# Trunk layer: windowed pooling mixer, then gated convolutional feed-forward block

A Trainium2 kernel in Tile, and a series of changes to it. Each change is traced through the code, then its result is given.

The kernel takes eight blocks of 128 rows through a staggered loop: `mixer_norm`, `mixer_window` and `mixer_out` scale banded window matrices by each row's reciprocal root mean square, multiply them with the rows on the TensorEngine and add the projected result back to `x`. `ffn_operand` then normalises and transposes each block into `n2f` and the first of the split operands `nops`. The two feed-forward products run as seven half-size products per block, each operand split into a high and a low float32r part, with a three-tap convolution and a Silu gate between them and the gated rows kept in DRAM. Most buffers are tagged slots that successive tiles share: a tile takes its slot at its first write and waits until an earlier tile's accesses have finished, and reads are ordered behind writes of the same tile.

## The inputs

The reference program's inputs, by name, type and shape:

~~~text
x: float32 [1, 1024, 1024]
norm_mix_g: float32 [1, 1024]
norm_ffn_g: float32 [1, 1024]
pool_w: float32 [1, 4, 256, 256]
pool_b: float32 [1, 1024]
pool_scale: float32 [1, 1024]
s5_lam_re: float32 [0, 64, 64]
s5_lam_im: float32 [0, 64, 64]
s5_log_dt: float32 [0, 64]
s5_b_re: float32 [0, 64, 64, 16]
s5_b_im: float32 [0, 64, 64, 16]
s5_c_re: float32 [0, 64, 16, 64]
s5_c_im: float32 [0, 64, 16, 64]
s5_d: float32 [0, 1024]
s5_w_out: float32 [0, 1024, 2048]
s5_b_out: float32 [0, 2048]
lru_w_in: float32 [0, 1024, 2048]
lru_conv_w: float32 [0, 4, 1024]
lru_conv_b: float32 [0, 1024]
lru_w_a: float32 [0, 4, 256, 256]
lru_b_a: float32 [0, 1024]
lru_w_x: float32 [0, 4, 256, 256]
lru_b_x: float32 [0, 1024]
lru_lam: float32 [0, 1024]
lru_w_out: float32 [0, 1024, 1024]
sb_w_qkv: float32 [0, 1024, 3072]
sb_q_g: float32 [0, 64]
sb_k_g: float32 [0, 64]
sb_w_o: float32 [0, 1024, 1024]
ffn_w_in: float32 [1, 1024, 5632]
ffn_conv_w: float32 [1, 3, 5632]
ffn_conv_b: float32 [1, 5632]
ffn_w_out: float32 [1, 2816, 1024]
~~~

## The kernel

This version passes the check below.

~~~python
from contextlib import ExitStack
import concourse.bass as bass
import concourse.tile as tile
from concourse import mybir
from concourse._compat import with_exitstack
F32 = mybir.dt.float32
F32R = mybir.dt.float32r
BF16 = mybir.dt.bfloat16
AF = mybir.ActivationFunctionType
ALU = mybir.AluOpType
PSUM = bass.MemoryType.PSUM
P = 128
S = 1024
D = 1024
F = 2816
NS = S // P
NK = D // P
NF = F // P
NG = 4
GRP = D // NG
WINDOWS = (2, 4, 8, 16)
HALO = 16
EPS = 1e-6
CW, CB, GM = 0, 3 * 2 * NF, 4 * 2 * NF
GF = GM + NK
NPAR = GF + NK
FAC = P
B0 = FAC + 2 * NG * HALO
BD = B0 + NG * P
NOPS_A = 3
ACT_GAIN = 7
NH = 512
NP2 = NF // 2
@with_exitstack
def trunk_kernel(ctx: ExitStack, tc: tile.TileContext, x, consts, par, rows, pool_w, w_in, w_out, out):
    nc = tc.nc
    const = ctx.enter_context(tc.tile_pool(name="const", bufs=1))
    dram = ctx.enter_context(tc.tile_pool(name="dram", bufs=1, space=bass.MemoryType.DRAM))
    ps_x = ctx.enter_context(tc.tile_pool(name="ps_x", bufs=2, space=PSUM))
    nop_a = ctx.enter_context(tc.tile_pool(name="nop_a", bufs=1))
    work = ctx.enter_context(tc.tile_pool(name="work", bufs=1))
    mid = ExitStack()
    n2_pool = mid.enter_context(tc.tile_pool(name="n2_pool", bufs=1))
    pre = ExitStack()
    pp = pre.enter_context(tc.tile_pool(name="pre", bufs=1, side="right"))
    ps_p = pre.enter_context(tc.tile_pool(name="ps_p", bufs=3, space=PSUM))
    def bank2(name):
        return ps_p.tile([P, 2 * NH], F32, tag="ps", name=name)
    def raw_tile(name):
        return work.tile([P, 2, D], F32, tag="raw", name=name, bufs=2)
    def hl_tile(name):
        return work.tile([P, 2, NH], F32R, tag="hl", name=name, bufs=7)
    def split(src, name):
        t = hl_tile(name)
        nc.scalar.activation(t[:, 0, :], src, AF.Copy)
        nc.vector.tensor_tensor(t[:, 1, :], src, t[:, 0, :].bitcast(F32), ALU.subtract)
        return t
    xs = {}
    def load_x(j):
        if j < 2 or j == NS - 1:
            xs[j] = work.tile([P, D], F32, tag="hl", name=f"x{j}", bufs=7)
        else:
            xs[j] = pp.tile([P, D], F32, tag="x", name=f"x{j}", bufs=5)
        nc.sync.dma_start(xs[j], x[j * P : (j + 1) * P, :])
    cst = pp.tile([P, BD], F32, tag="cst", name="cst")
    band = pp.tile([P, NG, P], F32, tag="band", name="band")
    x_edge = work.tile([P, D], F32, tag="ha", name="x_edge", bufs=1)
    edge_band = work.tile([P, NG, P], F32, tag="sum", name="edge_band", bufs=3)
    def affine(t, src, op, fill, base, pattern, step):
        nc.gpsimd.affine_select(out=t, in_=src, compare_op=op, fill=fill, base=base, pattern=pattern, channel_multiplier=step)
    nc.gpsimd.memset(x_edge[:HALO, :], 0.0)
    for g, w in enumerate(WINDOWS):
        e = edge_band[:, g, :].rearrange("p (j t) -> p j t", t=HALO)
        nc.gpsimd.memset(edge_band[:, g, :], 1.0 / w)
        affine(e, e, ALU.is_gt, 0.0, w - HALO, [[-HALO, NS], [-1, HALO]], 1)
        affine(e, e, ALU.is_ge, 0.0, HALO - 1, [[HALO, NS], [0, HALO]], -1)
    for g, w in enumerate(WINDOWS):
        m = band[:, g, :]
        nc.gpsimd.memset(m, 1.0 / w)
        affine(m, m, ALU.is_ge, 0.0, 0, [[1, P]], -1)
        affine(m, m, ALU.is_gt, 0.0, w, [[-1, P]], 1)
        affine(m, m, ALU.not_equal, 1.0 / w - 1.0, 0, [[1, P]], -1)
    par_sb = const.tile([P, NPAR], F32, tag="par", name="par_sb")
    wp_raw = raw_tile("wp_raw").rearrange("p a (c d) -> p (a c) d", d=GRP)
    rows_b = raw_tile("rows_b")
    scale_b, bias_b = rows_b[:, 0, :], rows_b[:, 1, :]
    load_x(0)
    nc.sync.dma_start(cst, consts)
    nc.sync.dma_start(x_edge[HALO:, :], x.rearrange("(j r) d -> j r d", r=P)[: NS - 1, P - HALO :, :])
    nc.sync.dma_start(par_sb, par)
    nc.sync.dma_start(scale_b, rows[:1, :].to_broadcast([P, D]))
    load_x(1)
    for g in range(0, NG, 2):
        nc.sync.dma_start(wp_raw[:, 2 * g : 2 * g + 4, :], pool_w[g : g + 2].rearrange("g (k p) d -> p (g k) d", p=P))
    load_x(2)
    nc.sync.dma_start(bias_b, rows[1:, :].to_broadcast([P, D]))
    for j in range(3, NS):
        load_x(j)
    eps_t = const.tile([P, 1], F32, tag="eps", name="eps_t")
    nc.vector.memset(eps_t, EPS)
    ident = cst[:, :FAC]
    fac = cst[:, FAC:B0].rearrange("p (c t) -> p c t", t=HALO)
    band0 = cst[:, B0:].rearrange("p (g s) -> p g s", s=P)
    def rstd_of(src, name):
        junk = pp.tile([P, D], BF16, tag="junk", name=f"junk_{name}")
        st = pp.tile([P, 4], F32, tag="st", name=f"st_{name}", bufs=8)
        nc.scalar.activation(junk, src, AF.Square, accum_out=st[:, 0:1])
        nc.scalar.activation(st[:, 1:2], st[:, 0:1], AF.Sqrt, bias=eps_t, scale=1.0 / D)
        nc.vector.tensor_scalar(st[:, 0:1], st[:, 0:1], 1.0 / D, EPS, op0=ALU.mult, op1=ALU.add)
        nc.vector.reciprocal(st[:, 2:3], st[:, 1:2])
        nc.vector.scalar_tensor_tensor(st[:, 3:4], st[:, 2:3], st[:, 0:1], st[:, 2:3], op0=ALU.mult, op1=ALU.mult)
        nc.vector.tensor_scalar(st[:, 3:4], st[:, 3:4], -0.5, 1.5, op0=ALU.mult, op1=ALU.add)
        nc.vector.tensor_tensor(st[:, 2:3], st[:, 2:3], st[:, 3:4], ALU.mult)
        return st[:, 2:3]
    bands, marks, stats = {}, {}, {}
    def edge_norm():
        nc.vector.tensor_scalar(edge_band, edge_band, rstd_of(x_edge, "e"), None, op0=ALU.mult)
    def mixer_norm(j):
        t = bands[j] = pp.tile([P, NG, P], F32, tag="bandr", name=f"bandr{j}", bufs=2)
        nc.vector.tensor_scalar(t, band if j else band0, stats[j], None, op0=ALU.mult)
    def windows(ps, src, weights):
        for c in range(NK):
            nc.tensor.matmul(ps[:, c * P : (c + 1) * P], src[:, c * P : (c + 1) * P], weights[:, c // 2, :], start=True, stop=True)
    bias_hl = pp.tile([P, D], F32R, tag="bias_hl", name="bias_hl")
    mean_w = pp.tile([P, P], F32R, tag="mean_w", name="mean_w")
    def mixer_bias():
        nc.vector.memset(mean_w.bitcast(F32), 2.0 / P)
        nc.vector.tensor_tensor(bias_b, bias_b, scale_b, ALU.mult)
        nc.scalar.activation(bias_hl, bias_b, AF.Copy)
        low = slice(P // 2, P)
        nc.vector.tensor_tensor(bias_hl[low, :], bias_b[low, :], bias_hl[low, :].bitcast(F32), ALU.subtract)
    edges = pp.tile([P, NK, P], F32, tag="edges", name="edges")
    def mixer_edges():
        ps = bank2("ps_edges")
        windows(ps, x_edge, edge_band)
        nc.scalar.activation(edges, ps.rearrange("p (c s) -> p c s", c=NK), AF.Copy)
    wph = pp.tile([P, 2 * NG, GRP], F32R, tag="wph", name="wph")
    wpl = pp.tile([P, 2 * NG, GRP], F32R, tag="wpl", name="wpl")
    def mixer_weights():
        for c in range(2 * NG):
            g = c // 2
            nc.vector.scalar_tensor_tensor(
                wp_raw[:, c, :], scale_b[:, g * GRP : (g + 1) * GRP], par_sb[:, GM + c : GM + c + 1], wp_raw[:, c, :], op0=ALU.mult, op1=ALU.mult
            )
            if c % 2:
                cs = slice(c - 1, c + 1)
                nc.scalar.activation(wph[:, cs, :], wp_raw[:, cs, :], AF.Copy)
                nc.vector.tensor_tensor(wpl[:, cs, :], wp_raw[:, cs, :], wph[:, cs, :].bitcast(F32), ALU.subtract)
    ds = {}
    def mixer_window(j):
        ps = bank2(f"psd{j}")
        windows(ps, xs[j], bands.pop(j))
        dh = pp.tile([P, NK, P], F32R, tag="dh", name=f"dh{j}", bufs=2)
        dl = pp.tile([P, NK, P], F32R, tag="dl", name=f"dl{j}", bufs=1)
        ps3 = ps.rearrange("p (c s) -> p c s", c=NK)
        first = ps3[:, :, :HALO]
        if j == 0:
            nc.vector.tensor_tensor(first, first, fac, ALU.mult)
        else:
            nc.vector.tensor_tensor(first, first, edges[:, :, j * HALO : (j + 1) * HALO], ALU.add)
        nc.scalar.activation(dh, ps3, AF.Copy)
        nc.vector.tensor_tensor(dl, ps3, dh.bitcast(F32), ALU.subtract)
        ds[j] = (dh, dl)
    n2s = {}
    x1_dram = dram.tile([S, D], F32, tag="x1_dram", name="x1_dram")
    def mixer_out(j):
        dh, dl = ds.pop(j)
        ps = bank2(f"psy{j}")
        for h in range(2):
            cols = slice(h * NH, (h + 1) * NH)
            for c in range(4 * h, 4 * h + 4):
                o = ps[:, c // 2 * GRP : (c // 2 + 1) * GRP]
                for i, (a, w) in enumerate(((dh, wph), (dh, wpl), (dl, wph))):
                    nc.tensor.matmul(o, a[:, c, :], w[:, c, :], start=c % 4 == 0 and i == 0, stop=False, skip_group_check=True)
            nc.tensor.matmul(ps[:, cols], mean_w, bias_hl[:, cols], start=False, stop=True, skip_group_check=True)
        x1 = xs.pop(j)
        marks[j] = nc.vector.tensor_tensor(x1, ps, x1, ALU.add).ins
        nc.sync.dma_start(x1_dram[j * P : (j + 1) * P, :], x1)
        r = rstd_of(x1, f"b{j}")
        diag = pp.tile([P, P], F32, tag="diag", name=f"diag{j}", bufs=2)
        nc.vector.tensor_scalar(diag, ident, r, None, op0=ALU.mult)
        n2s[j] = (x1, diag)
    n2f = n2_pool.tile([P, NK, S], F32, tag="n2f", name="n2f")
    nops = {}
    def nop_tile(pool, name):
        return pool.tile([P, 2, 4, NH], F32R, tag="nop", name=name, bufs=NOPS_A if pool is nop_a else 7 - NOPS_A)
    for b in ("B11", "T1", "B21"):
        nops[b] = nop_tile(nop_a, b)
    def ffn_operand(j):
        x1, diag = n2s.pop(j)
        ps = bank2(f"pst{j}")
        for c in range(NK):
            nc.tensor.matmul(ps[:, c * P : (c + 1) * P], x1[:, c * P : (c + 1) * P], diag, start=True, stop=True)
        cols = slice(j * P, (j + 1) * P)
        ps3 = ps.rearrange("p (c s) -> p c s", c=NK)
        gain = par_sb[:, GF : GF + NK]
        for c in range(ACT_GAIN):
            nc.scalar.activation(n2f[:, c, cols], ps3[:, c, :], AF.Identity, scale=gain[:, c : c + 1])
        rest = slice(ACT_GAIN, NK)
        nc.vector.tensor_tensor(n2f[:, rest, cols], ps3[:, rest, :], gain[:, rest].unsqueeze(2).to_broadcast([P, NK - ACT_GAIN, P]), ALU.mult)
        lo, hi = slice(0, 4), slice(4, 8)
        if j < NS // 2:
            split_n(nops["B11"], n2f[:, lo, cols], cols)
            split_n(nops["B21"], n2f[:, hi, cols], cols)
            return
        cols0 = slice(cols.start - NH, cols.stop - NH)
        b11, b12, b21, b22 = n2f[:, lo, cols0], n2f[:, lo, cols], n2f[:, hi, cols0], n2f[:, hi, cols]
        sub(b11, b12, b11)
        split_n(nops["T1"], b11, cols0)
        sub(b12, b22, b12)
        sub(b21, b21, b22)
    def split_n(t, src, cols=slice(None), ks=slice(None)):
        h = t[:, 0, ks, cols]
        nc.scalar.activation(h, src, AF.Copy)
        nc.vector.tensor_tensor(t[:, 1, ks, cols], src, h.bitcast(F32), ALU.subtract)
    order = [j + k * NP2 for j in range(NP2) for k in range(2)]
    raws, sums, aops = {}, {}, {}
    def load_in(n):
        raws[n] = raw_tile(f"win{n}")
        nc.sync.dma_start(raws[n], w_in[order[n]])
    def sub(out, a, b):
        nc.vector.tensor_tensor(out, a, b, ALU.subtract)
    def add(out, a, b):
        nc.vector.tensor_tensor(out, a, b, ALU.add)
    def tmp(name):
        return work.tile([P, NH], F32, tag="sum", name=name, bufs=3)
    def prep_in(n, op):
        a11, a12, a21, a22 = (raws[n][:, i, k * NH : (k + 1) * NH] for i in range(2) for k in range(2))
        if op in ("S1", "S2") and (n, "S3") not in sums:
            s3 = sums[n, "S3"] = tmp(f"S3_{n}")
            sub(s3, a11, a21)
            add(a21, a21, a22)
        if op in ("S2", "S4") and (n, "S2") not in sums:
            sums[n, "S2"] = a11
            sub(a11, a21, a11)
        if op == "S4":
            sub(a12, a12, a11)
        if op == "S3":
            src = sums[n, "S3"]
        else:
            src = {"A11": a11, "A12": a12, "S1": a21, "A22": a22, "S2": a11, "S4": a12}[op]
        aops[n, op] = split(src, f"{op}s_{n}")
        if op == "A22" and n + 2 < NF:
            load_in(n + 2)
    def product(bank, a, b, opens):
        m = 0
        for k in range(4):
            ks = slice(k * P, (k + 1) * P)
            for i, l in ((0, 0), (0, 1), (1, 0)):
                nc.tensor.matmul(bank, a[:, i, ks], b[:, l, k, :], start=opens and m == 0, stop=m == 11, skip_group_check=not opens)
                m += 1
    STEPS = {
        "P1": ("A11", "B11", "X"), "P6": ("S2", "T2", "Y"), "P5": ("S1", "T1", "Z"), "P2": ("A12", "B21", "X"),
        "P7": ("S3", "T3", "Y"), "P3": ("S4", "B22", "Z"), "P4": ("A22", "T4", "Y"),
    }
    banks, hid = {}, {}
    def small(tag, name, bufs):
        return work.tile([P, NH], F32, tag=tag, name=name, bufs=bufs)
    def step(n, p):
        a, b, z = STEPS[p]
        opens = p in ("P1", "P6", "P5")
        if opens:
            pool = ps_x if z == "X" else ps_yz
            banks[n, z] = pool.tile([P, NH], F32, tag=z, name=f"{z}{n}")
        bank = banks[n, z]
        product(bank, aops.pop((n, a)), nops[b], opens)
        tt = nc.vector.tensor_tensor
        if p == "P1":
            hid[n, "q1"] = small("q1", f"q1_{n}", 2)
            nc.scalar.activation(hid[n, "q1"], bank, AF.Copy)
        elif p == "P2":
            hid[n, "a"] = work.tile([P, S], F32, tag="ha", name=f"ha{n}", bufs=1)
            nc.scalar.activation(hid[n, "a"][:, :NH], bank, AF.Copy)
        elif p == "P6":
            hid[n, "q2"] = tmp(f"q2_{n}") if n < 2 else late.tile([P, NH], F32, tag="q2", name=f"q2_{n}", bufs=2)
            tt(hid[n, "q2"], bank, hid[n, "q1"], ALU.add)
            if n < 2:
                tt(hid[n, "a"][:, NH:], banks[n, "Z"], hid[n, "q2"], ALU.add)
        elif p == "P5":
            hid[n, "r"] = right.tile([P, NH], F32, tag="r", name=f"r_{n}", bufs=2)
            tt(hid[n, "r"], bank, hid[n, "q1"], ALU.add)
        elif p == "P7":
            hid[n, "b"] = late.tile([P, S], F32, tag="hb", name=f"hb{n}", bufs=1)
            tt(hid[n, "b"][:, NH:], bank, hid[n, "r"], ALU.add)
        elif p == "P3":
            if n >= 2:
                tt(hid[n, "a"][:, NH:], bank, hid[n, "q2"], ALU.add)
        else:
            tt(hid[n, "b"][:, :NH], bank, hid[n, "q1"], ALU.add)
    def conv(src, f, kind):
        t = late.tile([P, S], F32, tag=kind, name=f"{kind}{f}", bufs=2)
        w = [par_sb[:, CW + 3 * f + i : CW + 3 * f + i + 1] for i in range(3)]
        nc.scalar.activation(t, src, AF.Identity, bias=par_sb[:, CB + f : CB + f + 1], scale=w[2])
        nc.vector.scalar_tensor_tensor(t[:, 1:], src[:, : S - 1], w[1], t[:, 1:], op0=ALU.mult, op1=ALU.add)
        nc.vector.scalar_tensor_tensor(t[:, 2:], src[:, : S - 2], w[0], t[:, 2:], op0=ALU.mult, op1=ALU.add)
        return t
    g_dram = [dram.tile([P, S], F32, tag=f"g{j}", name=f"g_dram{j}") for j in range(NF)]
    def gated(n):
        j = order[n]
        val = conv(hid[n, "a"], j, "val")
        gate = conv(hid[n, "b"], NF + j, "gate")
        nc.scalar.activation(gate, gate, AF.Silu)
        nc.vector.tensor_tensor(val, val, gate, ALU.mult)
        nc.sync.dma_start(g_dram[j], val)
    events = [(n, p) for p in ("P1", "P2") for n in range(2)]
    events += [(n, p) for p in ("P5", "P3") for n in range(2)] + [(n, p) for n in range(2) for p in ("P6", "P7", "P4")]
    events += [(n, p) for n in range(2, NF) for p in STEPS]
    LOOK = 5
    def prep_event(k):
        if k < len(events):
            n, p = events[k]
            prep_in(n, STEPS[p][0])
    def event(k):
        if k >= 4:
            prep_event(k + LOOK)
        n, p = events[k]
        step(n, p)
        if p == "P4":
            gated(n)
    def stat(j):
        if j in xs and j not in stats:
            stats[j] = rstd_of(xs[j], f"a{j}")
    stat(0)
    for j in range(NS + 4):
        if j < NS:
            mixer_norm(j)
        if j == 0:
            edge_norm()
            stat(1)
        if 0 <= j - 1 < NS:
            mixer_window(j - 1)
        if j == 1:
            mixer_edges()
            mixer_weights()
            mixer_bias()
        if 0 <= j - 2 < NS:
            mixer_out(j - 2)
        if 0 <= j - 4 < NS:
            ffn_operand(j - 4)
        if j in (4, 6):
            load_in(j // 2 - 2)
        if 5 <= j <= 8:
            with tc.issue_after(marks[j - 2]):
                prep_event(j - 5)
        if j in (8, 10, 11):
            event((8, 10, 11).index(j))
        stat(j + 2)
        stat(j + 1)
    pre.close()
    nop_b = ctx.enter_context(tc.tile_pool(name="nop_b", bufs=1, side="right"))
    right = ctx.enter_context(tc.tile_pool(name="right", bufs=1, side="right"))
    ps_yz = ctx.enter_context(tc.tile_pool(name="ps_yz", bufs=3, space=PSUM))
    for b in ("T2", "T3", "B22", "T4"):
        nops[b] = nop_tile(nop_b, b)
    for k in range(4, 4 + LOOK):
        with tc.issue_after(marks[NS - 1]):
            prep_event(k)
    s0, s1 = slice(0, NH), slice(NH, S)
    lo, hi = slice(0, 4), slice(4, 8)
    halves = [slice(0, 2), slice(2, 4)]
    t1, t3, b22, t4 = n2f[:, lo, s0], n2f[:, lo, s1], n2f[:, hi, s1], n2f[:, hi, s0]
    event(3)
    event(4)
    for ks in halves:
        split_n(nops["B22"], b22[:, ks], ks=ks)
    event(5)
    event(6)
    for ks in halves:
        sub(b22[:, ks], b22[:, ks], t1[:, ks])
        split_n(nops["T2"], b22[:, ks], ks=ks)
    event(7)
    event(8)
    for ks in halves:
        split_n(nops["T3"], t3[:, ks], ks=ks)
    for ks in halves:
        add(t4[:, ks], t4[:, ks], t1[:, ks])
        split_n(nops["T4"], t4[:, ks], ks=ks)
    mid.close()
    late_stack = ExitStack()
    late = late_stack.enter_context(tc.tile_pool(name="late", bufs=1))
    for k in range(9, len(events)):
        event(k)
    late_stack.close()
    fin = ctx.enter_context(tc.tile_pool(name="fin", bufs=1))
    free = []
    def take(name):
        if not free:
            take.n += 1
            if take.n <= 2:
                t = raw_tile(f"blk{take.n}").rearrange("p a (b s) -> p (a b) s", s=NH)
            elif take.n <= 9:
                pool = nop_a if take.n in (3, 5, 6) else nop_b
                t = pool.tile([P, 8, NH], F32, tag="nop", name=f"blk{take.n}", bufs=NOPS_A if pool is nop_a else 7 - NOPS_A)
            else:
                return work.tile([P, NH], F32, tag="q1", name=f"blk_{name}", bufs=2)
            free.extend(t[:, i, :] for i in range(t.shape[1]))
        return free.pop(0)
    take.n = 0
    s_half = (s0, s1)
    src = {
        "A11": lambda f: g_dram[f][:, s0], "A21": lambda f: g_dram[f][:, s1],
        "A12": lambda f: g_dram[f + NP2][:, s0], "A22": lambda f: g_dram[f + NP2][:, s1],
        "B11": lambda f: w_out[f * P : (f + 1) * P, s0], "B12": lambda f: w_out[f * P : (f + 1) * P, s1],
        "B21": lambda f: w_out[(f + NP2) * P : (f + NP2 + 1) * P, s0],
        "B22": lambda f: w_out[(f + NP2) * P : (f + NP2 + 1) * P, s1],
    }
    blk = {}
    def load_block(name, f):
        t = blk[name, f] = take(f"{name}_{f}")
        nc.sync.dma_start(t, src[name](f))
    streamed = {}
    def load_stream(name, f):
        t = streamed[name, f] = fin.tile([P, NH], F32, tag="stream", name=f"{name}s_{f}", bufs=STREAMS)
        nc.sync.dma_start(t, src[name](f))
    def prep_out(p, f):
        a = {k: blk.get((k, f)) for k in ("A11", "A21", "A22", "B11", "B12", "B22")}
        if p == "P1":
            l, r = a["A11"], a["B11"]
        elif p == "P2":
            l, r = streamed.pop(("A12", f)), streamed.pop(("B21", f))
            add(a["A21"], a["A21"], a["A22"])
            sub(a["B11"], a["B12"], a["B11"])
        elif p == "P6":
            sub(a["A11"], a["A21"], a["A11"])
            l, r = a["A11"], tmp(f"oT2_{f}")
            sub(r, a["B22"], a["B11"])
        elif p == "P5":
            l, r = a["A21"], a["B11"]
        elif p == "P7":
            l, r = tmp(f"oS3_{f}"), tmp(f"oT3_{f}")
            sub(l, a["A22"], a["A11"])
            sub(r, a["B22"], a["B12"])
        elif p == "P3":
            l, r = streamed.pop(("A12", f)), a["B22"]
            sub(l, l, a["A11"])
        else:
            l, r, t2 = a["A22"], streamed.pop(("B21", f)), tmp(f"oT4_{f}")
            sub(t2, a["B22"], a["B11"])
            sub(r, r, t2)
        return split(l, f"oA{p}_{f}"), split(r, f"oB{p}_{f}")
    chains = {"P1": ("X", True), "P2": ("Y", True), "P6": ("X", True), "P5": ("Y", True), "P7": ("X", False), "P3": ("Y", False), "P4": ("X", False)}
    oevents = [(p, f) for p in chains for f in range(NP2)]
    obanks, oops, zs = {}, {}, {}
    def z_tile(name, i):
        return fin.tile([P, NH], F32, tag="z", name=f"{name}_{i}", bufs=12)
    starts = []
    def z_start(name, i, rows_, cols):
        z = zs[name, i] = z_tile(name, i)
        r = rows_ * NH + i * P
        nc.sync.dma_start(z, x1_dram[r : r + P, s_half[cols]])
        add(z, z, zs["q1", i])
    def z_add(name, set_, rows_, cols, last):
        for i in range(4):
            z = zs[name, i]
            add(z, obanks[set_, i], z)
            if last:
                r = rows_ * NH + i * P
                nc.sync.dma_start(out[r : r + P, s_half[cols]], z)
    for f in range(NP2):
        load_block("A11", f)
        load_block("B11", f)
    todo = [(name, f) for f in range(NP2) for name in ("A21", "A22", "B12", "B22")]
    OLOOK, TAIL, STREAMS = 2, 3, 4
    SLOOK = OLOOK + STREAMS // 2 - 1
    for k in range(-SLOOK, len(oevents)):
        p, f = oevents[k + SLOOK] if k + SLOOK < len(oevents) else (None, 0)
        for name in {"P2": ("A12", "B21"), "P3": ("A12",), "P4": ("B21",)}.get(p, ()):
            load_stream(name, f)
        if k < -OLOOK:
            continue
        if k + OLOOK < len(oevents):
            e = oevents[k + OLOOK]
            for _ in range(2 if e[0] in ("P1", "P2") else 0):
                load_block(*todo.pop(0))
            oops[e] = prep_out(*e)
        if k < 0:
            continue
        p, f = oevents[k]
        set_, opens = chains[p]
        if f == 0 and opens:
            for i in range(4):
                tag = ("XXYY" if set_ == "X" else "YZZZ")[i]
                pool = ps_x if tag == "X" else ps_yz
                obanks[set_, i] = pool.tile([P, NH], F32, tag=tag, name=f"o{p}{i}")
        if k >= len(oevents) - TAIL:
            if f < NP2 - 1:
                continue
            steps = [(i, g) for i in range(4) for g in range(NP2 - TAIL, NP2)]
        else:
            steps = [(i, f) for i in range(4)]
        for i, g in steps:
            a, b = oops[p, g]
            for m, (u, v) in enumerate(((0, 0), (0, 1), (1, 0))):
                nc.tensor.matmul(
                    obanks[set_, i], a[:, u, i * P : (i + 1) * P], b[:, v, :],
                    start=opens and g == 0 and m == 0, stop=g == NP2 - 1 and m == 2, skip_group_check=not opens,
                )
        if starts and f >= 4:
            z_start(*starts.pop(0))
        if f == NP2 - 1:
            if p == "P1":
                for i in range(4):
                    zs["q1", i] = z_tile("q1", i)
                    nc.scalar.activation(zs["q1", i], obanks["X", i], AF.Copy)
                starts = [("z11", i, 0, 0) for i in range(4)]
            elif p == "P2":
                z_add("z11", "Y", 0, 0, True)
                starts = [("z12", i, 0, 1) for i in range(4)]
            elif p == "P6":
                z_add("z12", "X", 0, 1, False)
                starts = [("z22", i, 1, 1) for i in range(4)]
            elif p == "P5":
                z_add("z22", "Y", 1, 1, False)
            elif p == "P7":
                z_add("z22", "X", 1, 1, True)
                starts = [("z21", i, 1, 0) for i in range(4)]
            elif p == "P3":
                z_add("z12", "Y", 0, 1, True)
            else:
                z_add("z21", "X", 1, 0, True)
def constants():
    import numpy as np
    r, t, h = np.arange(P)[:, None], np.arange(P), np.arange(HALO)
    blocks = [np.eye(P)]
    blocks += [np.tile(w / np.minimum(h + 1, w), (P, 2)) for w in WINDOWS]
    inside = [(r > t - w) & (r <= t) for w in WINDOWS]
    blocks += [(m - np.eye(P) * np.minimum(t + 1, w)) / w for m, w in zip(inside, WINDOWS)]
    return np.concatenate(blocks, axis=1).astype(np.float32)
def kernel(**inputs):
    import numpy as _np
    import concourse.bacc as _bacc
    import concourse.tile as _tile
    from concourse import mybir as _mybir
    from concourse.bass_utils import run_bass_kernel_spmd as _run
    a = {k: _np.asarray(v) for k, v in inputs.items()}
    columns = lambda v, n: v.reshape(n, P).T
    conv_w = a["ffn_conv_w"][0].reshape(3, 2 * NF, P).transpose(2, 1, 0).reshape(P, 3 * 2 * NF)
    arrays = {
        "x": a["x"][0],
        "consts": constants(),
        "par": _np.concatenate(
            [conv_w, columns(a["ffn_conv_b"][0], 2 * NF), columns(a["norm_mix_g"][0], NK), columns(a["norm_ffn_g"][0], NK)], axis=1
        ),
        "rows": _np.stack([a["pool_scale"][0], a["pool_b"][0]]),
        "pool_w": a["pool_w"][0],
        "w_in": a["ffn_w_in"][0].reshape(NK, P, 2, NF, P).transpose(3, 1, 2, 0, 4).reshape(NF, P, 2, D),
        "w_out": a["ffn_w_out"][0],
    }
    arrays = {f"in_{k}_dram": _np.ascontiguousarray(v) for k, v in arrays.items()}
    nc = _bacc.Bacc("TRN2", target_bir_lowering=False, num_devices=1)
    args = [
        nc.dram_tensor(k, v.shape, _mybir.dt.from_np(v.dtype), kind="ExternalInput").ap() for k, v in arrays.items()
    ]
    args.append(nc.dram_tensor("out_0_dram", (S, D), F32, kind="ExternalOutput").ap())
    with _tile.TileContext(nc) as tc:
        trunk_kernel(tc, *args)
    r = _run(nc, [arrays], core_ids=[0])
    return r.results[0]["out_0_dram"].reshape(1, S, D)
~~~

## The check

Each version is built for the chip and then run in the instruction-level simulator with its race detector on. The run must end, and the outputs must be finite and agree with the reference within bounds. A version can fail by a data race (a PSUM bank conflict among them), a semaphore race, a deadlock, NaN or inf, wrong values, a read of memory that it has not written, or a refusal by the build. The simulator fills memory that was never written with NaN and refuses most reads of bytes that still belong to an earlier tile. Tile gives a tile its slot at its first write; tiles of one tag take their slots in the order in which the code first writes them, while other ready work may be reordered; a deadlock over slots is found when the kernel is built.

## Change 1, to the kernel above

~~~diff
--- before.py
+++ after.py
@@ -60,7 +60,7 @@
         if j < 2 or j == NS - 1:
             xs[j] = work.tile([P, D], F32, tag="hl", name=f"x{j}", bufs=7)
         else:
-            xs[j] = pp.tile([P, D], F32, tag="x", name=f"x{j}", bufs=5)
+            xs[j] = pp.tile([P, D], F32, tag="x", name=f"x{j}", bufs=3)
         nc.sync.dma_start(xs[j], x[j * P : (j + 1) * P, :])
     cst = pp.tile([P, BD], F32, tag="cst", name="cst")
     band = pp.tile([P, NG, P], F32, tag="band", name="band")
~~~

The change lowers the number of slots of tag `x`, which hold `x2` to `x6`, from five to three, and leaves all loads where they are. Two things are to be checked: whether `x7` still gets its `hl` slot and is loaded before its readers, and whether the stores and reads that release `x2` and `x3` can run while the earlier-written loads of `x5` and `x6` wait.

`x0`, `x1` and `x7` are the first three tiles of tag `hl`, which has seven slots, and the load of `x7` needs no slot of tag `x`. Its first reader is `stat(7)` at `j = 5`, which the write of that tile orders behind the load. This place holds.

Tag `x` now has three slots, taken by `x2`, `x3` and `x4`, so the load of `x5` needs one of them released. Each is read by `rstd_of(x1, f"b{j}")` in `mixer_out`: `x2` at `j = 4`, the others later. That call's Square writes a tile of tag `junk`, which has one slot, and tiles of one tag are first written in code order. `stat(j + 2)` at `j = 3` already placed `junk_a5` before `junk_b2`, and the Square that writes `junk_a5` reads `x5`.

So `x5` waits for `x2`, `x2` for `junk_b2`, `junk_b2` for `junk_a5`, and `junk_a5` for `x5`. No slot of `x` is free, `x6` stands behind `x5`, and the circle is closed.

Verdict: it deadlocks.

Result: the version deadlocked.

~~~text
DeadlockException: Deadlock detected!
Tile x5_139 (needed by I-140, InstDMACopy from kernel.py::64) is waiting for a slot of tag 'x' of pool 'pre' (bufs=3); all of that tag's slots are held by x2_132, x3_135, x4_137.
Tile win2_1050 (needed by I-1051, InstDMACopy from kernel.py::220) is waiting for a slot of tag 'raw' of pool 'work' (bufs=2); all of that tag's slots are held by win0_480, win1_657.
If the tiles on a line above must be live at the same time, raise bufs= for their tag or give some of them another tag.
  line 555, in kernel: with _tile.TileContext(nc) as tc:
~~~

## Change 2, to the kernel above

~~~diff
--- before.py
+++ after.py
@@ -28,7 +28,7 @@
 B0 = FAC + 2 * NG * HALO
 BD = B0 + NG * P
 NOPS_A = 3
-ACT_GAIN = 7
+XBUFS = 3
 NH = 512
 NP2 = NF // 2
 @with_exitstack
@@ -94,7 +94,7 @@
         nc.sync.dma_start(wp_raw[:, 2 * g : 2 * g + 4, :], pool_w[g : g + 2].rearrange("g (k p) d -> p (g k) d", p=P))
     load_x(2)
     nc.sync.dma_start(bias_b, rows[1:, :].to_broadcast([P, D]))
-    for j in range(3, NS):
+    for j in range(3, 2 + XBUFS):
         load_x(j)
     eps_t = const.tile([P, 1], F32, tag="eps", name="eps_t")
     nc.vector.memset(eps_t, EPS)
@@ -146,6 +146,17 @@
                 cs = slice(c - 1, c + 1)
                 nc.scalar.activation(wph[:, cs, :], wp_raw[:, cs, :], AF.Copy)
                 nc.vector.tensor_tensor(wpl[:, cs, :], wp_raw[:, cs, :], wph[:, cs, :].bitcast(F32), ALU.subtract)
+    gain_b = work.tile([P, D], F32, tag="ha", name="gain_b", bufs=1)
+    def gain_rows():
+        spread = work.tile([P, NK, P], F32, tag="hl", name="spread", bufs=7)
+        gain = par_sb[:, GF : GF + NK].unsqueeze(2).to_broadcast([P, NK, P])
+        nc.vector.tensor_tensor(spread, ident[:, None, :].to_broadcast([P, NK, P]), gain, ALU.mult)
+        ps = bank2("ps_gain")
+        flat = spread.rearrange("p k s -> p (k s)")
+        for h in range(2):
+            cols = slice(h * NH, (h + 1) * NH)
+            nc.tensor.matmul(ps[:, cols], mean_w.bitcast(F32), flat[:, cols], start=True, stop=True)
+        nc.scalar.activation(gain_b, ps, AF.Copy, scale=P / 2.0)
     ds = {}
     def mixer_window(j):
         ps = bank2(f"psd{j}")
@@ -177,9 +188,8 @@
         marks[j] = nc.vector.tensor_tensor(x1, ps, x1, ALU.add).ins
         nc.sync.dma_start(x1_dram[j * P : (j + 1) * P, :], x1)
         r = rstd_of(x1, f"b{j}")
-        diag = pp.tile([P, P], F32, tag="diag", name=f"diag{j}", bufs=2)
-        nc.vector.tensor_scalar(diag, ident, r, None, op0=ALU.mult)
-        n2s[j] = (x1, diag)
+        n2 = n2s[j] = pp.tile([P, D], F32, tag="n2", name=f"n2_{j}", bufs=2)
+        nc.vector.scalar_tensor_tensor(n2, x1, r, gain_b, op0=ALU.mult, op1=ALU.mult)
     n2f = n2_pool.tile([P, NK, S], F32, tag="n2f", name="n2f")
     nops = {}
     def nop_tile(pool, name):
@@ -187,27 +197,24 @@
     for b in ("B11", "T1", "B21"):
         nops[b] = nop_tile(nop_a, b)
     def ffn_operand(j):
-        x1, diag = n2s.pop(j)
+        n2 = n2s.pop(j)
         ps = bank2(f"pst{j}")
         for c in range(NK):
-            nc.tensor.matmul(ps[:, c * P : (c + 1) * P], x1[:, c * P : (c + 1) * P], diag, start=True, stop=True)
+            nc.tensor.transpose(ps[:, c * P : (c + 1) * P], n2[:, c * P : (c + 1) * P], ident)
         cols = slice(j * P, (j + 1) * P)
         ps3 = ps.rearrange("p (c s) -> p c s", c=NK)
-        gain = par_sb[:, GF : GF + NK]
-        for c in range(ACT_GAIN):
-            nc.scalar.activation(n2f[:, c, cols], ps3[:, c, :], AF.Identity, scale=gain[:, c : c + 1])
-        rest = slice(ACT_GAIN, NK)
-        nc.vector.tensor_tensor(n2f[:, rest, cols], ps3[:, rest, :], gain[:, rest].unsqueeze(2).to_broadcast([P, NK - ACT_GAIN, P]), ALU.mult)
         lo, hi = slice(0, 4), slice(4, 8)
         if j < NS // 2:
-            split_n(nops["B11"], n2f[:, lo, cols], cols)
-            split_n(nops["B21"], n2f[:, hi, cols], cols)
+            split_n(nops["B11"], ps3[:, lo, :], cols)
+            split_n(nops["B21"], ps3[:, hi, :], cols)
+            nc.scalar.activation(n2f[:, :, cols], ps3, AF.Copy)
             return
         cols0 = slice(cols.start - NH, cols.stop - NH)
-        b11, b12, b21, b22 = n2f[:, lo, cols0], n2f[:, lo, cols], n2f[:, hi, cols0], n2f[:, hi, cols]
+        b11, b12, b21, b22 = n2f[:, lo, cols0], ps3[:, lo, :], n2f[:, hi, cols0], n2f[:, hi, cols]
+        nc.scalar.activation(b22, ps3[:, hi, :], AF.Copy)
         sub(b11, b12, b11)
         split_n(nops["T1"], b11, cols0)
-        sub(b12, b22, b12)
+        sub(n2f[:, lo, cols], b22, b12)
         sub(b21, b21, b22)
     def split_n(t, src, cols=slice(None), ks=slice(None)):
         h = t[:, 0, ks, cols]
@@ -333,8 +340,13 @@
             mixer_edges()
             mixer_weights()
             mixer_bias()
+            gain_rows()
         if 0 <= j - 2 < NS:
             mixer_out(j - 2)
+        if j in (4, 5):
+            load_x(j + 1)
+        if j == 4:
+            load_x(NS - 1)
         if 0 <= j - 4 < NS:
             ffn_operand(j - 4)
         if j in (4, 6):
~~~

The change normalises rows into `n2` with a broadcast `gain_b`, transposes `n2` instead of multiplying by `diag`, and issues the loads of `x5` to `x7` inside the loop. Two things are to be checked: whether all pools open together with `pre` fit in SBUF with `n2` and tag `x` as declared, and whether `gain_b` holds the `ha` slot only between the uses of `x_edge` and `ha0`.

Open beside `pre` are `const` with 0.75 KiB for `par`, `nop_a` with three slots of 16 KiB, `work` with 16 for `raw`, 28 for `hl`, 4 for `ha`, 6 for `sum` and 4 for `q1`, and `n2f` with 32: 138.75 KiB per partition. `XBUFS` bounds only the loop of loads; tag `x` still declares `bufs=5`, which is 20 KiB.

In `pre`, `n2` adds 8, `wph` and `wpl` 16, `dh` and `dl` 12, `bias_hl`, `edges` and `bandr` 12, and `cst`, `band`, `junk` and `mean_w` 7.5. Without the small `st` slots that makes 75.5 KiB, and 214.25 KiB in all. The Trainium skill, page "SBUF — State Buffer", gives about 208 KiB usable. The two `diag` slots that `n2` replaces took only 1 KiB, so `pre` no longer fits.

`gain_b` is first written at `j = 1`, after `mixer_edges` read `x_edge`, and last read at `j = 9`; `ha0` is written at `j = 11`. That place holds, but pool `pre` cannot be placed.

Verdict: the build refuses it.

Result: the version was refused by the build.

~~~text
ValueError: Not enough space for pool "pre" with 75.75 kb per partition, max_allocated=0 in MemoryType.SB. There was 69.0625 kb per partition left
  Pool allocated at kernel.py:45
  line 568, in kernel: trunk_kernel(tc, *args)
~~~

## Change 3, to the kernel above

This one passes the check and is taken as given; some later changes start from it.

~~~diff
--- before.py
+++ after.py
@@ -146,7 +146,19 @@
                 cs = slice(c - 1, c + 1)
                 nc.scalar.activation(wph[:, cs, :], wp_raw[:, cs, :], AF.Copy)
                 nc.vector.tensor_tensor(wpl[:, cs, :], wp_raw[:, cs, :], wph[:, cs, :].bitcast(F32), ALU.subtract)
-    ds = {}
+    def gain_rows():
+        spread = work.tile([P, NK, P], F32, tag="hl", name="spread", bufs=7)
+        gain = par_sb[:, GF : GF + NK].unsqueeze(2).to_broadcast([P, NK, P])
+        nc.vector.tensor_tensor(spread, ident[:, None, :].to_broadcast([P, NK, P]), gain, ALU.mult)
+        ps = bank2("ps_gain")
+        flat = spread.rearrange("p k s -> p (k s)")
+        for h in range(2):
+            cols = slice(h * NH, (h + 1) * NH)
+            nc.tensor.matmul(ps[:, cols], mean_w.bitcast(F32), flat[:, cols], start=True, stop=True)
+        gain_b = work.tile([P, D], F32, tag="ha", name="gain_b", bufs=1)
+        nc.scalar.activation(gain_b, ps, AF.Copy, scale=P / 2.0)
+        return gain_b
+    ds, gains = {}, []
     def mixer_window(j):
         ps = bank2(f"psd{j}")
         windows(ps, xs[j], bands.pop(j))
~~~

## Change 4, on top of change 3

~~~diff
--- before.py
+++ after.py
@@ -28,7 +28,6 @@
 B0 = FAC + 2 * NG * HALO
 BD = B0 + NG * P
 NOPS_A = 3
-ACT_GAIN = 7
 NH = 512
 NP2 = NF // 2
 @with_exitstack
@@ -60,7 +59,7 @@
         if j < 2 or j == NS - 1:
             xs[j] = work.tile([P, D], F32, tag="hl", name=f"x{j}", bufs=7)
         else:
-            xs[j] = pp.tile([P, D], F32, tag="x", name=f"x{j}", bufs=5)
+            xs[j] = pp.tile([P, D], F32, tag="x", name=f"x{j}", bufs=3)
         nc.sync.dma_start(xs[j], x[j * P : (j + 1) * P, :])
     cst = pp.tile([P, BD], F32, tag="cst", name="cst")
     band = pp.tile([P, NG, P], F32, tag="band", name="band")
@@ -146,6 +145,7 @@
                 cs = slice(c - 1, c + 1)
                 nc.scalar.activation(wph[:, cs, :], wp_raw[:, cs, :], AF.Copy)
                 nc.vector.tensor_tensor(wpl[:, cs, :], wp_raw[:, cs, :], wph[:, cs, :].bitcast(F32), ALU.subtract)
+    gain_b = work.tile([P, D], F32, tag="ha", name="gain_b", bufs=1)
     def gain_rows():
         spread = work.tile([P, NK, P], F32, tag="hl", name="spread", bufs=7)
         gain = par_sb[:, GF : GF + NK].unsqueeze(2).to_broadcast([P, NK, P])
@@ -155,10 +155,8 @@
         for h in range(2):
             cols = slice(h * NH, (h + 1) * NH)
             nc.tensor.matmul(ps[:, cols], mean_w.bitcast(F32), flat[:, cols], start=True, stop=True)
-        gain_b = work.tile([P, D], F32, tag="ha", name="gain_b", bufs=1)
         nc.scalar.activation(gain_b, ps, AF.Copy, scale=P / 2.0)
-        return gain_b
-    ds, gains = {}, []
+    ds = {}
     def mixer_window(j):
         ps = bank2(f"psd{j}")
         windows(ps, xs[j], bands.pop(j))
@@ -189,9 +187,8 @@
         marks[j] = nc.vector.tensor_tensor(x1, ps, x1, ALU.add).ins
         nc.sync.dma_start(x1_dram[j * P : (j + 1) * P, :], x1)
         r = rstd_of(x1, f"b{j}")
-        diag = pp.tile([P, P], F32, tag="diag", name=f"diag{j}", bufs=2)
-        nc.vector.tensor_scalar(diag, ident, r, None, op0=ALU.mult)
-        n2s[j] = (x1, diag)
+        n2 = n2s[j] = pp.tile([P, D], F32, tag="n2", name=f"n2_{j}", bufs=2)
+        nc.vector.scalar_tensor_tensor(n2, x1, r, gain_b, op0=ALU.mult, op1=ALU.mult)
     n2f = n2_pool.tile([P, NK, S], F32, tag="n2f", name="n2f")
     nops = {}
     def nop_tile(pool, name):
@@ -199,27 +196,24 @@
     for b in ("B11", "T1", "B21"):
         nops[b] = nop_tile(nop_a, b)
     def ffn_operand(j):
-        x1, diag = n2s.pop(j)
+        n2 = n2s.pop(j)
         ps = bank2(f"pst{j}")
         for c in range(NK):
-            nc.tensor.matmul(ps[:, c * P : (c + 1) * P], x1[:, c * P : (c + 1) * P], diag, start=True, stop=True)
+            nc.tensor.transpose(ps[:, c * P : (c + 1) * P], n2[:, c * P : (c + 1) * P], ident)
         cols = slice(j * P, (j + 1) * P)
         ps3 = ps.rearrange("p (c s) -> p c s", c=NK)
-        gain = par_sb[:, GF : GF + NK]
-        for c in range(ACT_GAIN):
-            nc.scalar.activation(n2f[:, c, cols], ps3[:, c, :], AF.Identity, scale=gain[:, c : c + 1])
-        rest = slice(ACT_GAIN, NK)
-        nc.vector.tensor_tensor(n2f[:, rest, cols], ps3[:, rest, :], gain[:, rest].unsqueeze(2).to_broadcast([P, NK - ACT_GAIN, P]), ALU.mult)
         lo, hi = slice(0, 4), slice(4, 8)
         if j < NS // 2:
-            split_n(nops["B11"], n2f[:, lo, cols], cols)
-            split_n(nops["B21"], n2f[:, hi, cols], cols)
+            split_n(nops["B11"], ps3[:, lo, :], cols)
+            split_n(nops["B21"], ps3[:, hi, :], cols)
+            nc.scalar.activation(n2f[:, :, cols], ps3, AF.Copy)
             return
         cols0 = slice(cols.start - NH, cols.stop - NH)
-        b11, b12, b21, b22 = n2f[:, lo, cols0], n2f[:, lo, cols], n2f[:, hi, cols0], n2f[:, hi, cols]
+        b11, b12, b21, b22 = n2f[:, lo, cols0], ps3[:, lo, :], n2f[:, hi, cols0], n2f[:, hi, cols]
+        nc.scalar.activation(b22, ps3[:, hi, :], AF.Copy)
         sub(b11, b12, b11)
         split_n(nops["T1"], b11, cols0)
-        sub(b12, b22, b12)
+        sub(n2f[:, lo, cols], b22, b12)
         sub(b21, b21, b22)
     def split_n(t, src, cols=slice(None), ks=slice(None)):
         h = t[:, 0, ks, cols]
@@ -345,6 +339,7 @@
             mixer_edges()
             mixer_weights()
             mixer_bias()
+            gain_rows()
         if 0 <= j - 2 < NS:
             mixer_out(j - 2)
         if 0 <= j - 4 < NS:
~~~

The change normalises rows into `n2` with `gain_b`, transposes `n2` in `ffn_operand`, and gives tag `x` three slots while all loads stay ahead of the loop. Two things are to be checked: whether the work that releases `x2` and `x3` can run while the loads of `x5` and `x6` wait for slots, and whether `n2f` and `nops` receive the former operands from `ps3`.

All loads are traced ahead of the loop, so `x2`, `x3` and `x4` fill the three slots of tag `x` and the load of `x5` waits for one of them. `ffn_operand` no longer reads `x1`, so the last uses of `x2` lie in `mixer_out(2)` at `j = 4`: the add, the store, the Square of `rstd_of` and the write of `n2`. That Square writes `junk_b2`. Tag `junk` has one slot and its tiles are first written in code order.

Since `xs` already contains 5, `stat(j + 2)` at `j = 3` traces `junk_a5` first, and its Square reads `x5`. Thus `x5` waits for `x2`, `x2` for `junk_b2`, `junk_b2` for `junk_a5`, and `junk_a5` for `x5`. `x3` and `x4` are released only after `junk_b3` and `junk_b4`, which stand still further back, so no slot of `x` comes free.

The operands agree: `ps3` holds the transposed `n2`, already multiplied by the gain, and the three subtractions keep their order and signs. The circle over `x` and `junk` alone stops the build.

Verdict: it deadlocks.

Result: the version deadlocked.

~~~text
DeadlockException: Deadlock detected!
Tile x5_139 (needed by I-140, InstDMACopy from kernel.py::63) is waiting for a slot of tag 'x' of pool 'pre' (bufs=3); all of that tag's slots are held by x2_132, x3_135, x4_137.
Tile win2_1001 (needed by I-1002, InstDMACopy from kernel.py::226) is waiting for a slot of tag 'raw' of pool 'work' (bufs=2); all of that tag's slots are held by win0_480, win1_643.
If the tiles on a line above must be live at the same time, raise bufs= for their tag or give some of them another tag.
  line 562, in kernel: with _tile.TileContext(nc) as tc:
~~~

## Change 5, on top of change 3

This one passes the check and is taken as given; later changes start from it.

~~~diff
--- before.py
+++ after.py
@@ -28,7 +28,7 @@
 B0 = FAC + 2 * NG * HALO
 BD = B0 + NG * P
 NOPS_A = 3
-ACT_GAIN = 7
+XBUFS = 3
 NH = 512
 NP2 = NF // 2
 @with_exitstack
@@ -60,7 +60,7 @@
         if j < 2 or j == NS - 1:
             xs[j] = work.tile([P, D], F32, tag="hl", name=f"x{j}", bufs=7)
         else:
-            xs[j] = pp.tile([P, D], F32, tag="x", name=f"x{j}", bufs=5)
+            xs[j] = pp.tile([P, D], F32, tag="x", name=f"x{j}", bufs=XBUFS)
         nc.sync.dma_start(xs[j], x[j * P : (j + 1) * P, :])
     cst = pp.tile([P, BD], F32, tag="cst", name="cst")
     band = pp.tile([P, NG, P], F32, tag="band", name="band")
@@ -94,7 +94,7 @@
         nc.sync.dma_start(wp_raw[:, 2 * g : 2 * g + 4, :], pool_w[g : g + 2].rearrange("g (k p) d -> p (g k) d", p=P))
     load_x(2)
     nc.sync.dma_start(bias_b, rows[1:, :].to_broadcast([P, D]))
-    for j in range(3, NS):
+    for j in range(3, 2 + XBUFS):
         load_x(j)
     eps_t = const.tile([P, 1], F32, tag="eps", name="eps_t")
     nc.vector.memset(eps_t, EPS)
@@ -189,9 +189,8 @@
         marks[j] = nc.vector.tensor_tensor(x1, ps, x1, ALU.add).ins
         nc.sync.dma_start(x1_dram[j * P : (j + 1) * P, :], x1)
         r = rstd_of(x1, f"b{j}")
-        diag = pp.tile([P, P], F32, tag="diag", name=f"diag{j}", bufs=2)
-        nc.vector.tensor_scalar(diag, ident, r, None, op0=ALU.mult)
-        n2s[j] = (x1, diag)
+        n2 = n2s[j] = pp.tile([P, D], F32, tag="n2", name=f"n2_{j}", bufs=2)
+        nc.vector.scalar_tensor_tensor(n2, x1, r, gains[0], op0=ALU.mult, op1=ALU.mult)
     n2f = n2_pool.tile([P, NK, S], F32, tag="n2f", name="n2f")
     nops = {}
     def nop_tile(pool, name):
@@ -199,27 +198,24 @@
     for b in ("B11", "T1", "B21"):
         nops[b] = nop_tile(nop_a, b)
     def ffn_operand(j):
-        x1, diag = n2s.pop(j)
+        n2 = n2s.pop(j)
         ps = bank2(f"pst{j}")
         for c in range(NK):
-            nc.tensor.matmul(ps[:, c * P : (c + 1) * P], x1[:, c * P : (c + 1) * P], diag, start=True, stop=True)
+            nc.tensor.transpose(ps[:, c * P : (c + 1) * P], n2[:, c * P : (c + 1) * P], ident)
         cols = slice(j * P, (j + 1) * P)
         ps3 = ps.rearrange("p (c s) -> p c s", c=NK)
-        gain = par_sb[:, GF : GF + NK]
-        for c in range(ACT_GAIN):
-            nc.scalar.activation(n2f[:, c, cols], ps3[:, c, :], AF.Identity, scale=gain[:, c : c + 1])
-        rest = slice(ACT_GAIN, NK)
-        nc.vector.tensor_tensor(n2f[:, rest, cols], ps3[:, rest, :], gain[:, rest].unsqueeze(2).to_broadcast([P, NK - ACT_GAIN, P]), ALU.mult)
         lo, hi = slice(0, 4), slice(4, 8)
         if j < NS // 2:
-            split_n(nops["B11"], n2f[:, lo, cols], cols)
-            split_n(nops["B21"], n2f[:, hi, cols], cols)
+            split_n(nops["B11"], ps3[:, lo, :], cols)
+            split_n(nops["B21"], ps3[:, hi, :], cols)
+            nc.scalar.activation(n2f[:, :, cols], ps3, AF.Copy)
             return
         cols0 = slice(cols.start - NH, cols.stop - NH)
-        b11, b12, b21, b22 = n2f[:, lo, cols0], n2f[:, lo, cols], n2f[:, hi, cols0], n2f[:, hi, cols]
+        b11, b12, b21, b22 = n2f[:, lo, cols0], ps3[:, lo, :], n2f[:, hi, cols0], n2f[:, hi, cols]
+        nc.scalar.activation(b22, ps3[:, hi, :], AF.Copy)
         sub(b11, b12, b11)
         split_n(nops["T1"], b11, cols0)
-        sub(b12, b22, b12)
+        sub(n2f[:, lo, cols], b22, b12)
         sub(b21, b21, b22)
     def split_n(t, src, cols=slice(None), ks=slice(None)):
         h = t[:, 0, ks, cols]
@@ -345,8 +341,13 @@
             mixer_edges()
             mixer_weights()
             mixer_bias()
+            gains.append(gain_rows())
         if 0 <= j - 2 < NS:
             mixer_out(j - 2)
+        if j in (4, 5):
+            load_x(j + 1)
+        if j == 4:
+            load_x(NS - 1)
         if 0 <= j - 4 < NS:
             ffn_operand(j - 4)
         if j in (4, 6):
~~~

## Change 6, on top of change 5

~~~diff
--- before.py
+++ after.py
@@ -146,6 +146,7 @@
                 cs = slice(c - 1, c + 1)
                 nc.scalar.activation(wph[:, cs, :], wp_raw[:, cs, :], AF.Copy)
                 nc.vector.tensor_tensor(wpl[:, cs, :], wp_raw[:, cs, :], wph[:, cs, :].bitcast(F32), ALU.subtract)
+    gain_b = work.tile([P, D], F32, tag="ha", name="gain_b", bufs=1)
     def gain_rows():
         spread = work.tile([P, NK, P], F32, tag="hl", name="spread", bufs=7)
         gain = par_sb[:, GF : GF + NK].unsqueeze(2).to_broadcast([P, NK, P])
@@ -155,10 +156,8 @@
         for h in range(2):
             cols = slice(h * NH, (h + 1) * NH)
             nc.tensor.matmul(ps[:, cols], mean_w.bitcast(F32), flat[:, cols], start=True, stop=True)
-        gain_b = work.tile([P, D], F32, tag="ha", name="gain_b", bufs=1)
         nc.scalar.activation(gain_b, ps, AF.Copy, scale=P / 2.0)
-        return gain_b
-    ds, gains = {}, []
+    ds = {}
     def mixer_window(j):
         ps = bank2(f"psd{j}")
         windows(ps, xs[j], bands.pop(j))
@@ -190,7 +189,7 @@
         nc.sync.dma_start(x1_dram[j * P : (j + 1) * P, :], x1)
         r = rstd_of(x1, f"b{j}")
         n2 = n2s[j] = pp.tile([P, D], F32, tag="n2", name=f"n2_{j}", bufs=2)
-        nc.vector.scalar_tensor_tensor(n2, x1, r, gains[0], op0=ALU.mult, op1=ALU.mult)
+        nc.vector.scalar_tensor_tensor(n2, x1, r, gain_b, op0=ALU.mult, op1=ALU.mult)
     n2f = n2_pool.tile([P, NK, S], F32, tag="n2f", name="n2f")
     nops = {}
     def nop_tile(pool, name):
@@ -341,7 +340,7 @@
             mixer_edges()
             mixer_weights()
             mixer_bias()
-            gains.append(gain_rows())
+            gain_rows()
         if 0 <= j - 2 < NS:
             mixer_out(j - 2)
         if j in (4, 5):
~~~

The change moves the `tile()` call of `gain_b` out of `gain_rows` and lets `mixer_out` read `gain_b` directly instead of `gains[0]`. Two things are to be checked: whether `gain_b` takes the single `ha` slot only after the last read of `x_edge`, and whether `gain_rows` writes `gain_b` before the first `mixer_out` reads it.

Tag `ha` has one slot, and a tile takes it at its first write. The moved `tile()` call writes nothing, so it claims nothing while `x_edge` is in use. `x_edge` is read by `rstd_of(x_edge, "e")` at `j = 0` and by the matmuls of `mixer_edges` at `j = 1`. The first write of `gain_b` is still `nc.scalar.activation(gain_b, ps, AF.Copy, scale=P / 2.0)`, traced after `mixer_edges()` in that iteration. None of those earlier readers needs `gain_b`, so the slot comes free and is taken in that order.

`gain_rows` no longer assigns `gain_b`, so the name inside it is the enclosing tile, the same one that `mixer_out` reads. The call stands at `j = 1` and `mixer_out(0)` at `j = 2`, and the write orders the read. `mixer_bias` has filled `mean_w` with `2.0 / P` before the call; the two matmuls cover all 1024 columns, and the factor `P / 2.0` restores the gain. `mixer_out(7)` at `j = 9` reads last, and `ha0` follows at `j = 11`.

Verdict: it passes the check.

Result: the version passed the check.
